# A change to a kernel

A Trainium2 kernel in Tile. Each change is traced through the code before it is run; then its result is given, and at the end why.

## The inputs

From the reference program:

~~~python
D_MODEL = 1024
BATCH = 1
SEQ = 512
DEPTH = 1
SSM_WIDTH = D_MODEL
SSM_GROUP = 16
SSM_GROUPS = SSM_WIDTH // SSM_GROUP
SSM_STATE = 64
SSM_CHUNK = 128
DT_MIN = 1e-3
DT_MAX = 1e-1
HEAD_DIM = 64
HEADS_PER_GROUP = D_MODEL // 128
DILATED_GROUPS = ((128, 1), (512, 4), (2048, 16))
N_DIL = len(DILATED_GROUPS)
ATTN_WIDTH = HEADS_PER_GROUP * HEAD_DIM
QKV_WIDTH = N_DIL * ATTN_WIDTH
ROPE_DIM = HEAD_DIM // 4
ROPE_THETA = 500000.0
Q_BLOCK = 128
NEG_INF = -1e30
EPS = 1e-6
SPLITS = (SSM_WIDTH, SSM_WIDTH, QKV_WIDTH, QKV_WIDTH, QKV_WIDTH, ATTN_WIDTH, D_MODEL, D_MODEL)
IN_WIDTH = sum(SPLITS)
kernel_name = "hybrid_s5_dilated_attn_gated_block"
~~~

The reference program's inputs, by name, type and shape:

~~~text
x: float32 [1, 512, 1024]
positions: int32 [1, 512]
norm_w: float32 [1, 1024]
w_in: float32 [1, 1024, 9216]
lam_re: float32 [1, 64, 64]
lam_im: float32 [1, 64, 64]
log_dt: float32 [1, 64]
b_re: float32 [1, 64, 64, 16]
b_im: float32 [1, 64, 64, 16]
c_re: float32 [1, 64, 16, 64]
c_im: float32 [1, 64, 16, 64]
d_skip: float32 [1, 1024]
w_glu: float32 [1, 1024, 1024]
q_norm_w: float32 [1, 3, 64]
k_norm_w: float32 [1, 3, 64]
w_ssm_out: float32 [1, 1024, 1024]
w_attn_out: float32 [1, 512, 1024]
w_o: float32 [1, 1024, 1024]
~~~

## The kernel

This version passes the check below. Parts that the changes do not touch are left out, as marked.

~~~python
import math
from contextlib import ExitStack
import numpy as np
import concourse.bass as bass
import concourse.tile as tile
from concourse import mybir
from concourse.masks import make_identity
from concourse._compat import with_exitstack
F32 = mybir.dt.float32
F32R = mybir.dt.float32r
I32 = mybir.dt.int32
AF = mybir.ActivationFunctionType
ALU = mybir.AluOpType
AX = mybir.AxisListType
PSUM = bass.MemoryType.PSUM
DRAM = bass.MemoryType.DRAM
P = 128
D = 1024
S = 512
KT = D // P
NB = S // P
G = 64
N = 64
Q = 16
T = 8
C = S // T
NJ = 8
NI = C // NJ
HD = 64
NP = 4
NG = 3
U0, ZS0, Q0, K0, V0, ZA0, RS0, RA0 = 0, 1024, 2048, 3584, 5120, 6656, 7168, 8192
EPS = 1e-6
BIG = 1e30
MAGIC = 12582912.0
# ... lines 36 to 38 left out
GELU_C = 0.7978845608028654
# ... lines 40 to 43 left out
PI_LO = float(np.nextafter(np.float32(math.pi), np.float32(0)))
INV_FREQ = [float(np.float32(np.float64(500000.0) ** np.float64(np.float32(-2.0 * i / 16.0)))) for i in range(8)]
@with_exitstack
def tile_hybrid_block(ctx: ExitStack, tc: tile.TileContext, x, positions, norm_w, w_in, lam_re, lam_im,
# ... lines 48 to 50 left out
    pe, act, dve, pool, sp = nc.tensor, nc.scalar, nc.vector, nc.gpsimd, nc.sync
    dbg = dbg or {}
    cst = ctx.enter_context(tc.tile_pool(name="cst", bufs=1))
    wp = ctx.enter_context(tc.tile_pool(name="wp", bufs=3))
    big = ctx.enter_context(tc.tile_pool(name="big", bufs=1))
    tmp = ctx.enter_context(tc.tile_pool(name="tmp", bufs=6))
    sml = ctx.enter_context(tc.tile_pool(name="sml", bufs=2))
    dram = ctx.enter_context(tc.tile_pool(name="dram", bufs=1, space=DRAM))
    ps_first = ExitStack()
    ps_p = ps_first.enter_context(tc.tile_pool(name="ps_p", bufs=3, space=PSUM))
    ps_g = ps_first.enter_context(tc.tile_pool(name="ps_g", bufs=5, space=PSUM))
    scr_t = big.tile([P, 4096], F32, name="scr", tag="s4")
    scr_o = [0]
    def scr(shape, dtype=F32):
        n = int(np.prod(shape[1:]))
        o = scr_o[0]
        scr_o[0] += n
        assert scr_o[0] <= 4096
        v = scr_t[0:shape[0], o:o + n]
        if len(shape) == 3:
            v = v.rearrange("p (a b) -> p a b", b=shape[2])
        elif len(shape) == 4:
            v = v.rearrange("p (a b c) -> p a b c", b=shape[2], c=shape[3])
        return v if dtype == F32 else v.bitcast(dtype)
    def bank(name):
        return ps_g.tile([P, 512], F32, name=name, tag="g")
    def t2k(name, dtype=F32):
        return tmp.tile([P, 512], dtype, name=name, tag="t2k")
    def split(hi, lo, src, scale=1.0, lo_eng=None):
        e = lo_eng or dve
        act.activation(hi, src, AF.Copy, scale=scale)
        if scale == 1.0:
            e.tensor_tensor(lo, src, hi.bitcast(F32), op=ALU.subtract)
        else:
            e.scalar_tensor_tensor(lo, src, scale, hi.bitcast(F32), op0=ALU.mult, op1=ALU.subtract)
    def rsqrt(y, v, shape, ta, tb, iters=3):
        dve.tensor_scalar(ta.bitcast(I32), v.bitcast(I32), 1, None, op0=ALU.logical_shift_right)
        dve.tensor_scalar(y.bitcast(I32), ta.bitcast(I32), -1.0, float(0x5F3759DF), op0=ALU.mult, op1=ALU.add)
        for _ in range(iters):
            dve.tensor_tensor(ta, y, y, op=ALU.mult)
            dve.scalar_tensor_tensor(tb, ta, -0.5, v, op0=ALU.mult, op1=ALU.mult)
            dve.scalar_tensor_tensor(y, tb, 1.5, y, op0=ALU.add, op1=ALU.mult)
    def mm3(o, lh, ll, rh, rl, first, last):
        pe.matmul(o, lh, rh, start=first, stop=False, skip_group_check=True)
        pe.matmul(o, lh, rl, start=False, stop=False, skip_group_check=True)
        pe.matmul(o, ll, rh, start=False, stop=last, skip_group_check=True)
# ... lines 97 to 99 left out
    def section(w, k0, k1, *cols):
        return [w[0][k0 * P:k1 * P, c:c + n] for c, n in cols]
    def cm_spec(w, c0, kts=KT):
        return (section(w, 0, kts, (c0, P)), kts, P)
    def tok_spec(w, *cols):
        return [(section(w, 4 * h, 4 * h + 4, *cols), 4, 256) for h in range(2)]
    def wide_spec(w, *cols):
        return [(section(w, 2 * h, 2 * h + 2, *cols), 2, 512) for h in range(4)]
# ... lines 108 to 120 left out
    def head(base, g, hp):
        return (base + g * 512 + hp * P, P)
# ... lines 123 to 137 left out
    def prefetch(n):
        while len(loaded) < min(n, len(plan)):
            loaded.append(load_w(*plan[len(loaded)]))
    def get_w():
        i = taken[0]
        taken[0] += 1
        prefetch(i + 1 + look)
        return loaded[i]
    def load_w(srcs, kts, cols):
        raw = wp.tile([P, kts, cols], F32, name="w_raw", tag="w_raw", bufs=2)
        w = cols // len(srcs)
        for i, s in enumerate(srcs):
            sp.dma_start(raw[:, :, i * w:(i + 1) * w], s.rearrange("(k p) c -> p k c", p=P))
        hi = wp.tile([P, kts, cols], F32R, name="w_hi", tag="w_hi")
        lo = wp.tile([P, kts, cols], F32R, name="w_lo", tag="w_lo")
        split(hi, lo, raw, lo_eng=lo_w[0])
        return hi, lo
    def cm_unit(rh, rl, kts=KT):
        hi, lo = get_w()
        ps = ps_p.tile([P, 512], F32, name="pj", tag="pj")
        for k in range(kts):
            mm3(ps, hi[:, k], lo[:, k], rh[:, k], rl[:, k], k == 0, k == kts - 1)
        return ps
    ident = cst.tile([P, P], F32, name="ident")
    make_identity(nc, ident)
    nw8 = big.tile([KT, P], F32, name="nw8", tag="s7a")
    act.dma_start(nw8, norm_w[0].rearrange("(k p) -> k p", p=P))
    nwc = cst.tile([P, KT], F32, name="nwc")
# ... lines 166 to 168 left out
    x_all = big.tile([P, NB, D], F32, name="x_all", tag="s3")
# ... lines 170 to 177 left out
    hT_hi = cst.tile([P, KT, S], F32R, name="hT_hi")
    hT_lo = cst.tile([P, KT, S], F32R, name="hT_lo")
# ... lines 180 to 184 left out
    junk = big.tile([P, D], F32, name="junk", tag="s6a")
# ... lines 186 to 209 left out
    if "hT" in dbg:
        sp.dma_start(dbg["hT"], hT_hi.bitcast(F32).rearrange("p k s -> p (k s)"))
    ud = dram.tile([8, Q, 8, T, C], F32, name="ud")
    Xs = big.tile([P, 2, NI, G // 2 * NJ], F32, name="Xs", tag="s2")
    Xsv = Xs.rearrange("p a i (g j) -> p a g j i", j=NJ)
    def load_u(j, Uj=None):
        if Uj is None:
            Uj = t2k("Uj")
        sp.dma_start(Uj, ud[j].rearrange("q g s c -> s q g c"))
        return Uj.rearrange("p (g c) -> p g c", g=8)
    def coef(dst, j, a1, a2, n0, n1, t, eng):
        n, ng = n1 - n0, dst.shape[1]
        sh = [P, ng, n, Q]
        gs = slice(ng * j, ng * j + ng)
        ar = AT[:, 0, gs, n0:n1].unsqueeze(3).broadcast_to(sh)
        ai = AT[:, 1, gs, n0:n1].unsqueeze(3).broadcast_to(sh)
        tv = t[:, 0:ng * n * Q].rearrange("p (g k q) -> p g k q", g=ng, k=n)
        dve.tensor_tensor(dst, a1.unsqueeze(2).broadcast_to(sh), ar, op=ALU.mult)
        eng.tensor_tensor(tv, a2.unsqueeze(2).broadcast_to(sh), ai, op=ALU.mult)
        dve.tensor_tensor(dst, dst, tv, op=ALU.add)
    def u_unit(j, ps=None):
        if ps is None:
            ps = cm_unit(hT_hi, hT_lo)
        uT = t2k("uT")
        act.copy(uT.rearrange("p (h r c) -> p r c h", h=2, r=4), ps.rearrange("p (r c h) -> p r c h", r=4, h=2))
        sp.dma_start(ud[j].rearrange("q g s c -> g q (s c)"), uT)
    def w_unit(j):
        ba = ab[j % 2][:, 0:8 * T * Q].rearrange("p (g k q) -> p g k q", g=8, k=T)
        g8 = slice(8 * j, 8 * j + 8)
        coef(ba, j, BB[:, g8], BB2[:, g8], 1, T + 1, ab[2], pool)
        W = big.tile([P, 8, P], F32, name="W", tag=("s6a", "s6b")[j % 2])
        for h in range(2):
            ps = bank("wps")
            for g in range(4):
                pe.transpose(ps[:, g * P:(g + 1) * P], ba[:, 4 * h + g].rearrange("p k q -> p (k q)"), ident)
            act.copy(W[:, 4 * h:4 * h + 4].rearrange("p g n -> p (g n)"), ps)
        return W
    def x_unit(j, W):
        Uj = load_u(j)
        ps = bank("xps")
        pv = ps.rearrange("p (a g c) -> p a g c", a=2, g=4)
        for g in range(8):
            for a in range(2):
                h = g % 2
                pe.matmul(pv[64 * h:64 * h + 64, a, g // 2, :], W[:, g, 64 * a:64 * a + 64], Uj[:, g, :],
                          start=True, stop=True, skip_group_check=True)
        for a in range(2):
            act.copy(Xsv[:, a, 4 * j:4 * j + 4], pv[:, a].rearrange("p g (j i) -> p g j i", j=NJ))
    first = [(get_w(), ps_p.tile([P, 512], F32, name="pj", tag="pj")) for _ in range(3)]
    for h in range(2):
        for (hi, lo), ps in first:
# ... lines 261 to 270 left out
    sp.dma_start(dt, log_dt.rearrange("o g -> g o"))
    def exp_exact(dst, src, shape, pfx):
        k = scr(shape)
        r = scr(shape)
# ... lines 275 to 288 left out
        dve.scalar_tensor_tensor(dst, dst, 1.0, m, op0=ALU.add, op1=ALU.mult)
        dve.tensor_tensor(dst, dst, pw2.bitcast(F32), op=ALU.mult)
# ... lines 291 to 300 left out
        act.activation(cs, r, AF.Sin, scale=0.5)
# ... lines 302 to 313 left out
    pw = big.tile([G, 2, 9, N], F32, name="pw", tag="s7a")
# ... lines 315 to 333 left out
    tq = big.tile([G, 2, 4, N], F32, name="tq", tag="s7b")
    for n in (1, 2, 4):
# ... lines 336 to 340 left out
        dve.tensor_tensor(tq[:, :, 0:n], a, bi_, op=ALU.mult)
        dve.tensor_tensor(o[:, 0], o[:, 0], tq[:, 1, 0:n], op=ALU.subtract)
        dve.tensor_tensor(o[:, 1], o[:, 1], tq[:, 0, 0:n], op=ALU.add)
    AT = cst.tile([P, 2, G, 9], F32, name="AT")
    fT = cst.tile([P, 2, G], F32, name="fT")
    pool.memset(AT[:, 0, :, 8:9], 1.0)
    pool.memset(AT[:, 1, :, 8:9], 0.0)
    for i in range(2):
        ps = bank("atp")
        for k in range(8):
            for h in range(2):
                pe.matmul(ps[64 * h:64 * h + 64, (7 - k) * G:(8 - k) * G], pw[:, i, k], ident[:G, :G], start=True, stop=True,
                          skip_group_check=True)
        act.copy(AT[:, i, :, 0:8], ps.rearrange("p (k g) -> p g k", k=8))
    ps = bank("ftp")
    for i in range(2):
        for h in range(2):
            pe.matmul(ps[64 * h:64 * h + 64, i * G:(i + 1) * G], pw[:, i, 8], ident[:G, :G], start=True, stop=True,
                      skip_group_check=True)
    act.copy(fT.rearrange("p a g -> p (a g)"), ps[:, 0:2 * G])
    A4 = cst.tile([P, 2, 2, G // 2], F32, name="A4")
    ATv = AT.rearrange("p a (g two) k -> p a two g k", two=2)
    for h in range(2):
        sl = slice(64 * h, 64 * h + 64)
        for i in range(2):
            pool.tensor_copy(A4[sl, i, i], ATv[sl, 0, h, :, 0])
        pool.tensor_copy(A4[sl, 1, 0], ATv[sl, 1, h, :, 0])
        pool.tensor_scalar(A4[sl, 0, 1], ATv[sl, 1, h, :, 0], -1.0, None, op0=ALU.mult)
    dd = big.tile([P, 4, G, Q], F32, name="dd", tag="s1")
    D1, D2, BB, BB2 = (dd[:, i] for i in range(4))
    bv = [b_re[0].rearrange("g n q -> n g q"), b_im[0].rearrange("g n q -> n g q")]
    sp.dma_start(D1[0:64], bv[0])
    sp.dma_start(D1[64:128], bv[1])
    sp.dma_start(D2[0:64], bv[1])
    sp.dma_start(D2[64:128], bv[0])
    pool.tensor_scalar(D2[0:64], D2[0:64], -1.0, None, op0=ALU.mult)
    nca = 8 * 9 * Q
    abt = big.tile([P, 4096], F32, name="ab", tag="s5")
    ab = [abt[:, i * nca:(i + 1) * nca] for i in range(3)]
    fr = fT[:, 0, :].unsqueeze(2).broadcast_to([P, G, Q])
    fi = fT[:, 1, :].unsqueeze(2).broadcast_to([P, G, Q])
    tbs = [t[:, 0:G * Q].rearrange("p (g q) -> p g q", g=G) for t in ab]
    pool.tensor_tensor(tbs[0], D2, fi, op=ALU.mult)
    dve.tensor_tensor(BB, D1, fr, op=ALU.mult)
    dve.tensor_tensor(BB, BB, tbs[0], op=ALU.add)
    pool.tensor_tensor(tbs[1], D1, fi, op=ALU.mult)
    dve.tensor_tensor(BB2, D2, fr, op=ALU.mult)
    dve.tensor_tensor(BB2, BB2, tbs[1], op=ALU.subtract)
    sgn = cst.tile([P, 1], F32, name="sgn")
    pool.memset(sgn[0:64], 1.0)
    pool.memset(sgn[64:128], -1.0)
    Ws = {}
    def wx(*js):
        for j in js:
            if j < 8:
                Ws[j] = w_unit(j)
            if j > 0:
                x_unit(j - 1, Ws.pop(j - 1))
# ... lines 399 to 401 left out
    sza = cst.tile([P, NP, S], F32, name="sza")
    gd = dram.tile([2, KT, P, S], F32, name="gd")
    def silu2(dst, ps):
        th = t2k("th")
        act.activation(th, ps, AF.Tanh, scale=0.5)
        dve.scalar_tensor_tensor(dst, th, 1.0, ps, op0=ALU.add, op1=ALU.mult)
    def za_unit(c):
        ps = cm_unit(hT_hi, hT_lo)
        silu2(sza[:, c], ps)
    def zs_unit(c):
        ps = cm_unit(hT_hi, hT_lo)
        z = t2k("z")
        silu2(z, ps)
        sp.dma_start(gd[0, c], z)
    def rs_unit(c):
        ps = cm_unit(hT_hi, hT_lo)
        th = t2k("th")
        act.activation(th, ps, AF.Tanh, scale=0.5)
        sp.dma_start(gd[1, c], th)
    rad = dram.tile([KT, P, S], F32, name="rad")
    def ra_unit(c):
        ps = cm_unit(hT_hi, hT_lo)
        th = t2k("th")
        act.activation(th, ps, AF.Tanh, scale=0.5)
        sp.dma_start(rad[c], th)
# ... lines 427 to 441 left out
    maskA = cst.tile([P, 2, P], F32, name="maskA")
    dve.tensor_scalar(maskA[:, 0], colt, rowt, BIG, op0=ALU.is_lt, op1=ALU.mult)
    dve.tensor_scalar(maskA[:, 1], colt, rowt, BIG, op0=ALU.is_gt, op1=ALU.mult)
    maskB = cst.tile([P, 2, P], F32, name="maskB")
# ... lines 446 to 462 left out
    wcol = cst.tile([P, NG, 2], F32, name="wcol")
    wps = bank("wcp")
    for g in range(NG):
        for a in range(2):
            wd = sml.tile([1, 2, HD], F32, name="wd", bufs=2)
# ... lines 468 to 473 left out
    tC = cst.tile([P, NG, NB, 2, 16], F32, name="tC")
    tS = cst.tile([P, NG, NB, 2, 16], F32, name="tS")
# ... lines 476 to 484 left out
    def tok_granule():
        pss = [ps_p.tile([P, 512], F32, name="pj", tag="pj") for _ in range(2)]
# ... lines 487 to 497 left out
    def v0_unit(hp, V):
        ps = cm_unit(hT_hi, hT_lo)
        vt = t2k("vt")
        act.copy(vt.rearrange("p (b r j) -> p r b j", r=4, b=4), ps.rearrange("p (r b j) -> p r b j", r=4, b=4))
        def finish():
            pt = bank("vtp")
            for b in range(NB):
                pe.transpose(pt[:, b * P:(b + 1) * P], vt[:, b * P:(b + 1) * P], ident)
            act.copy(V[:, 0].rearrange("p b c -> p (b c)"), pt)
        return finish
    def v_granule(hp, V):
        pss = tok_granule()
        for b in range(2):
            act.copy(V[:, 1:3, 2 * b:2 * b + 2], pss[b].rearrange("p (r g c) -> p g r c", r=2, g=2))
    def new_v():
        return big.tile([P, NG, NB, P], F32, name="V", tag="s6a")
    scn = big.tile([P, 4096], F32, name="scn", tag="s3")
    A4x = scn[:, 0:1024].rearrange("p (o a m) -> p o a m", o=2, a=2)
    tas = [scn[:, 1024 * i:1024 * i + 1024].rearrange("p (o a m) -> p o a m", o=2, a=2) for i in (1, 2)]
    E = scn[:, 3072:3584].rearrange("p (a m) -> p a m", a=2)
# ... lines 518 to 520 left out
    H = G // 2
# ... lines 522 to 535 left out
    def step(dst, prev, x):
        ta = tas[n_ta[0] % 2]
        n_ta[0] += 1
        dve.tensor_tensor(ta, prev.unsqueeze(1).broadcast_to([P, 2, 2, H * NJ]), A4x, op=ALU.mult)
        dve.tensor_tensor(dst, x, ta[:, :, 0], op=ALU.add)
        dve.tensor_tensor(dst, dst, ta[:, :, 1], op=ALU.add)
    Ev = E.rearrange("p a (g j) -> p a g j", j=NJ)
    def run_end(i):
        step(E, Xs[:, :, 0] if i == 1 else E, Xs[:, :, i])
    def run_carry(j):
        t = tas[0][:, :, :, 0:H]
        dve.tensor_tensor(t, Ev[:, :, :, j - 1].unsqueeze(1).broadcast_to([P, 2, 2, H]), A64, op=ALU.mult)
        cur = Ev[:, :, :, j]
        for i in range(2):
            dve.tensor_tensor(cur, cur, t[:, :, i], op=ALU.add)
    def run_first():
        ta = tas[1]
        dve.tensor_tensor(ta, E.unsqueeze(1).broadcast_to([P, 2, 2, H * NJ]), A4x, op=ALU.mult)
        tv = ta.rearrange("p o a (g j) -> p o a g j", j=NJ)
        xv_ = Xs[:, :, 0].rearrange("p a (g j) -> p a g j", j=NJ)
        for i in range(2):
            dve.tensor_tensor(xv_[:, :, :, 1:NJ], xv_[:, :, :, 1:NJ], tv[:, :, i, :, 0:NJ - 1], op=ALU.add)
    scan_work = [scan_tables]
    scan_work += [lambda i=i: run_end(i) for i in range(1, NI)]
    scan_work += [lambda j=j: run_carry(j) for j in range(1, NJ)]
    scan_work += [run_first]
    scan_work += [lambda i=i: step(Xs[:, :, i], Xs[:, :, i - 1], Xs[:, :, i]) for i in range(1, NI)]
    V = None
    fill = list(order)
    def filler():
        nonlocal V
        kind, c = fill.pop(0)
        if kind == "v0":
            V = new_v()
            v0_unit(0, V)()
        elif kind == "v":
            v_granule(0, V)
        else:
            {"za": za_unit, "zs": zs_unit, "rs": rs_unit, "ra": ra_unit}[kind](c)
# ... lines 575 to 577 left out
    gT_hi = big.tile([P, KT, S], F32R, name="gT_hi", tag="s3")
    gT_lo = big.tile([P, KT, S], F32R, name="gT_lo", tag="s4")
    Mb = [t.rearrange("p g q -> p (g q)").rearrange("p (g k) -> p g k", g=8) for t in (D1, D2, BB2)]
    for t in (D1, D2, BB2):
        pool.memset(t, 0.0)
    def ca_unit(j):
        cn = sml.tile([P, 2, P], F32, name="cn")
        rows = slice(j * P, (j + 1) * P)
        sp.dma_start(cn[:, 0, 0:64], c_re[0].rearrange("g p n -> (g p) n")[rows])
        sp.dma_start(cn[:, 0, 64:128], c_im[0].rearrange("g p n -> (g p) n")[rows])
        pool.tensor_copy(cn[:, 1, 0:64], cn[:, 0, 64:128])
        pool.tensor_copy(cn[:, 1, 64:128], cn[:, 0, 0:64])
        ps = bank("cps")
        for i in range(2):
            pe.transpose(ps[:, i * P:(i + 1) * P], cn[:, i], ident)
        p12 = sml.tile([P, 2, 8, Q], F32, name="p12")
        p12f = p12.rearrange("p a g q -> p a (g q)")
        dve.tensor_scalar(p12f[:, 0], ps[:, 0:P], sgn, None, op0=ALU.mult)
        act.activation(p12f[:, 1], ps[:, P:2 * P], AF.Copy, scale=-1.0)
        ca = ab[j % 3].rearrange("p (g k q) -> p g k q", g=8, k=9)
        for h in range(2):
            coef(ca[:, 4 * h:4 * h + 4], 2 * j + h, p12[:, 0, 4 * h:4 * h + 4], p12[:, 1, 4 * h:4 * h + 4], 0, 9,
                 abt[:, 3 * nca:], dve)
        dg = sml.tile([Q, 8, Q], F32, name="dg")
        sp.dma_start(dg.rearrange("q g p -> q (g p)"), d_skip[0:1, rows].to_broadcast([Q, P]))
        pool.tensor_tensor(dg, dg, ident[0:Q, 0:Q].unsqueeze(1).broadcast_to([Q, 8, Q]), op=ALU.mult)
        return ca, dg
    def m_unit(j, ca, dg):
        kt = big.tile([Q, 8, T, Q], F32, name="kt", tag=("s7a", "s7b")[j % 2])
        ps = bank("kps")
        for gg in range(8):
            a, b = gg % 4, gg // 4
            pe.matmul(ps[32 * a:32 * a + Q, b * P:(b + 1) * P], BB[:, 8 * j + gg, :], ca[:, gg, 1:9, :],
                      start=True, stop=True, skip_group_check=True, tile_position=(0, 32 * a))
        kv = kt.rearrange("q (b a) k p -> q a b (k p)", a=4)
        for a in range(4):
            act.copy(kv[:, a], ps[32 * a:32 * a + Q, 0:2 * P].rearrange("q (b m) -> q b m", b=2))
        pool.tensor_tensor(kt[:, :, T - 1, :], kt[:, :, T - 1, :], dg, op=ALU.add)
        M = Mb[j % 3]
        for t in range(T):
            pool.dma_start(M[Q * t:Q * t + Q, :, 0:P - Q * t], kt[:, :, t:].rearrange("q g k p -> q g (k p)"))
        return M
    def s_unit(j):
        o = 1024 + 8 * (C + 1) * (j % 2)
        Ss = uss[:, o:o + 8 * (C + 1)].rearrange("p (g c) -> p g c", g=8)
        pool.memset(Ss[:, :, 0:1], 0.0)
        Sv = Ss.rearrange("p (g two) c -> p two g c", two=2)
        for h in range(2):
            for a in range(2):
                act.copy(Sv[64 * a:64 * a + 64, h, :, 1:C + 1].rearrange("p g (j i) -> p g j i", j=NJ),
                         Xsv[64 * h:64 * h + 64, a, 4 * j:4 * j + 4])
        return Ss[:, :, 0:C]
    def y_unit(j, ca, M, Uj, Ss):
        ysb = t2k("ysb").rearrange("c (t m) -> c t m", t=4)
        ps = bank("yps")
        for g in range(8):
            o = [ps[64 - 64 * h:128 - 64 * h, g * C:(g + 1) * C] for h in range(2)]
            for h in range(2):
                pe.matmul(o[h], Uj[:, g, :], M[:, g, 64 * h:64 * h + 64], start=True, stop=False, skip_group_check=True)
            for h in range(2):
                pe.matmul(o[h], Ss[:, g, :], ca[:, g, 4 * h:4 * h + 4, :], start=False, stop=True,
                          skip_group_check=True)
        act.copy(ysb.rearrange("c t (g q) -> c g t q", q=Q), ps.rearrange("c (g t q) -> c g t q", g=8, t=4))
        return ysb
    def g_unit(j, ysb):
        yT = bank("yT")
        for r in range(NB):
            pe.transpose(yT[:, r * P:(r + 1) * P], ysb[:, NB - 1 - r], ident)
        yv = yT.rearrange("p (r h c) -> p r c h", h=2, r=4)
        s = t2k("gs")
        sv = s.rearrange("p (r c h) -> p r c h", r=4, h=2)
        act.copy(sv, yv)
        q = t2k("gq")
        act.activation(q, s, AF.Square, scale=math.sqrt(0.044715))
        dve.scalar_tensor_tensor(q, q, 1.0, s, op0=ALU.add, op1=ALU.mult)
        act.activation(q, q, AF.Tanh, scale=GELU_C)
        dve.scalar_tensor_tensor(q, q, 1.0, s, op0=ALU.add, op1=ALU.mult)
        split(gT_hi[:, j], gT_lo[:, j], q, scale=0.5)
    cas, dgs, Ms, Us, Ss_, ysbs = {}, {}, {}, {}, {}, {}
    for j in range(3):
        cas[j], dgs[j] = ca_unit(j)
# ... lines 659 to 665 left out
    uss = big.tile([P, 2 * 512 + 2 * 8 * (C + 1)], F32, name="uss", tag="s6b")
    for j in range(2):
        Us[j] = load_u(j, uss[:, 512 * (j % 2):512 * (j % 2) + 512])
    Ss_[0] = s_unit(0)
    for j in range(8):
# ... lines 671 to 673 left out
        ysbs[j] = y_unit(j, cas.pop(j), Ms.pop(j), Us.pop(j), Ss_.pop(j))
        if j + 3 < 8:
            cas[j + 3], dgs[j + 3] = ca_unit(j + 3)
        if j + 2 < 8:
            Us[j + 2] = load_u(j + 2, uss[:, 512 * (j % 2):512 * (j % 2) + 512])
        if j + 1 < 8:
            Ss_[j + 1] = s_unit(j + 1)
# ... lines 681 to 689 left out
    def wide_granule(th, tl, mid=None):
        pss = [ps_p.tile([P, 512], F32, name="pj", tag="pj") for _ in range(NB)]
        for kq in range(4):
            if mid:
                mid(kq)
            hi, lo = get_w()
            for r in range(NB):
                for k in range(2):
                    kk = 2 * kq + k
                    mm3(pss[r], th[:, kk, r * P:(r + 1) * P], tl[:, kk, r * P:(r + 1) * P], hi[:, k], lo[:, k],
                        kk == 0, kk == KT - 1)
        return pss
    def new_raw(i):
        return big.tile([P, NB, 256], F32, name="qraw", tag=("s7a", "s7b")[i])
    def qk_norm(gs, raws, sq):
        n = 4 * len(gs)
        v = sml.tile([P, 32], F32, name="qv", bufs=1)[:, 0:NB * n]
        rstd = sml.tile([P, 32], F32, name="qrstd", bufs=1)[:, 0:NB * n]
        qa = sml.tile([P, 32], F32, name="qa", bufs=1)[:, 0:NB * n]
        qb = sml.tile([P, 32], F32, name="qb", bufs=1)[:, 0:NB * n]
# ... lines 710 to 712 left out
        for i, (g, raw) in enumerate(zip(gs, raws)):
            rv = raw.rearrange("p r (h d) -> p r h d", h=4)
            dve.tensor_tensor(rv, rv, rs[:, :, 4 * i:4 * i + 4].unsqueeze(3).broadcast_to([P, NB, 4, HD]), op=ALU.mult)
            t1 = sml.tile([P, NB * 2, 2, 16], F32, name="rt1", bufs=1)
            t2 = sml.tile([P, NB * 2, 2, 16], F32, name="rt2", bufs=1)
# ... lines 718 to 742 left out
    def squares(sq, src):
        n = src.shape[1]
        s = t2k("qsq")
        act.activation(s[:, 0:n], src, AF.Square)
        sv = s[:, 0:n]
        sv = sv.rearrange("p (h d) -> p h d", d=HD) if len(sq.shape) == 2 else sv.rearrange("p (r h d) -> p r h d", r=2, d=HD)
        dve.tensor_reduce(sq, sv, AX.X, ALU.add)
    def qk_first(mid=None):
        pss = wide_granule(hT_hi, hT_lo, mid)
        raws = [new_raw(0), new_raw(1)]
        sq = sml.tile([P, NB, 8], F32, name="ssq")
        for r in range(NB):
            for i in range(2):
                act.copy(raws[i][:, r], pss[r][:, 256 * i:256 * i + 256])
            squares(sq[:, r], pss[r])
        qk_norm((0, 1), raws, sq)
        return raws
    def qk_second(hp, mid=None):
        pss = wide_granule(hT_hi, hT_lo, mid)
        raw = new_raw(0)
        V = new_v()
        sq = sml.tile([P, NB, 8], F32, name="ssq")[:, :, 0:4]
        for r in range(NB):
            act.copy(raw[:, r], pss[r][:, 0:256])
            squares(sq[:, r], pss[r][:, 0:256])
            act.copy(V[:, 1:3, r], pss[r][:, 256:512].rearrange("p (g c) -> p g c", g=2))
        qk_norm((2,), [raw], sq)
        return raw, V
    def qk_third(mid):
        pss = tok_granule()
        mid()
        raw = new_raw(0)
        sq = sml.tile([P, NB, 8], F32, name="ssq")[:, :, 0:4]
        for b in range(2):
            act.copy(raw[:, 2 * b:2 * b + 2].rearrange("p r c -> p (r c)"), pss[b])
            squares(sq[:, 2 * b:2 * b + 2], pss[b])
        qk_norm((2,), [raw], sq)
        return raw
    def scores(hp, QT, KA, KB):
        Pt = big.tile([P, 2, 2, NB, 256], F32, name="Pt", tag="s3")
        st = sml.tile([P, 2, 2, 2, NB], F32, name="st")
        def soft(h, kind, b, src):
            n0 = P if kind == 0 and b == 0 else 0
            o = Pt[:, h, kind, b, n0:256]
            nm = st[:, kind, 0, h, b:b + 1]
            dve.tensor_tensor_reduce(o, src[:, n0:256], (maskA_f, maskB_f)[kind][:, n0:256], 1.0, 3.0e38,
                                     ALU.add, ALU.min, nm)
            act.activation(o, o, AF.Exp, bias=nm, scale=-1.0, accum_out=st[:, kind, 1, h, b:b + 1])
# ... lines 791 to 814 left out
        sw = sml.tile([P, 2, 2, NB], F32, name="sw")
# ... lines 816 to 818 left out
        d = sml.tile([P, 2, 2, NB], F32, name="sd")
        nm = sml.tile([P, 2, NB], F32, name="snm")
        f = sml.tile([P, 2, 2, NB], F32, name="sf")
        lt = sml.tile([P, 2, NB], F32, name="slt")
# ... lines 823 to 830 left out
        dve.tensor_tensor(d, d, lt.unsqueeze(1).broadcast_to([P, 2, 2, NB]), op=ALU.mult)
        fb = sml.tile([P, 2, NB], F32, name="sfb")
# ... lines 833 to 843 left out
    def values(hp, Pt, V):
        ot = ps_o.tile([P, 512], F32, name="ot", tag="o")
        ov = ot.rearrange("d (r b j) -> d b r j", r=4, b=4)
        pend = []
        def pv(kind, bb, pts):
            for i in range(2):
                b = 2 * bb + i
# ... lines 851 to 888 left out
        at = t2k("at")
# ... lines 890 to 892 left out
    ps_p = ctx.enter_context(tc.tile_pool(name="ps_p2", bufs=4, space=PSUM))
    ps_g = ctx.enter_context(tc.tile_pool(name="ps_g2", bufs=3, space=PSUM))
    ps_o = ctx.enter_context(tc.tile_pool(name="ps_o", bufs=1, space=PSUM))
    yT_hi = big.tile([P, KT, S], F32R, name="yT_hi", tag="s1")
    yT_lo = big.tile([P, KT, S], F32R, name="yT_lo", tag="s2")
# ... lines 898 to 900 left out
        gs = t2k("gsum")
        pool.tensor_tensor(gs, gT_hi[:, c].bitcast(F32), gT_lo[:, c].bitcast(F32), op=ALU.add)
        pool.tensor_tensor(z, z, gs, op=ALU.mult)
        ps = cm_unit(gT_hi, gT_lo)
        th = t2k("gth")
        act.activation(th, ps, AF.Tanh, scale=0.5)
        dve.scalar_tensor_tensor(th, th, 1.0, z, op0=ALU.add, op1=ALU.mult)
        split(yT_hi[:, c], yT_lo[:, c], th, scale=0.25)
    m1 = big.tile([P, KT, S], F32, name="m1", tag="s5")
# ... lines 910 to 912 left out
        ps = cm_unit(yT_hi, yT_lo)
# ... lines 914 to 916 left out
    qkp = [big.tile([P, 4096], F32R, name="qkp", tag=t) for t in ("s1", "s2")]
    QT = [t[:, 0:1536].rearrange("p (g s) -> p g s", g=NG) for t in qkp]
    KA = [t[:, 1536:2048] for t in qkp]
    KB = [t[:, 2048:4096].rearrange("p (g h s) -> p g h s", g=2, h=2) for t in qkp]
# ... lines 921 to 927 left out
    QK = (QT, KA, KB)
    ptb = big.tile([P, 4, 512], F32, name="ptb", tag="s6b")
    PT = [ptb[:, i] for i in range(4)]
    aT = big.tile([P, 2, NP, S], F32R, name="aT", tag="s4")
    raws = qk_first()
    def turns():
        for g in range(2):
            qk_turn(g, raws[g], *QK)
# ... lines 936 to 938 left out
    for hp in range(NP):
        Pt = scores(hp, *QK)
        if hp < NP - 1:
            raws = qk_first()
            def mid(kq):
                if kq in (1, 2):
                    qk_turn(kq - 1, raws[kq - 1], *QK)
                if kq == 3:
                    values(hp, Pt, V)
            raw, V_next = qk_second(hp + 1, mid)
            V = V_next
# ... lines 950 to 960 left out
    mT_hi = big.tile([P, KT, S], F32R, name="mT_hi", tag="s1")
    mT_lo = big.tile([P, KT, S], F32R, name="mT_lo", tag="s2")
    for cc in range(KT // 2):
        hi, lo = get_w()
        for c2 in range(2):
# ... lines 966 to 968 left out
            ps = ps_p.tile([P, 512], F32, name="pj", tag="pj")
# ... lines 970 to 975 left out
    xr = big.tile([P, NB, D], F32, name="xr", tag="s3")
# ... lines 977 to 985 left out
_INS = ["x", "positions", "norm_w", "w_in", "lam_re", "lam_im", "log_dt", "b_re", "b_im", "c_re", "c_im",
        "d_skip", "w_glu", "q_norm_w", "k_norm_w", "w_ssm_out", "w_attn_out", "w_o"]
_OUTS = [((1, 512, 1024), "float32")]
def kernel(**inputs):
# ... lines 990 to 996 left out
    for name in _INS:
        a = _np.ascontiguousarray(inputs[name])
        arrays[f"in_{name}_dram"] = a
        args.append(nc.dram_tensor(f"in_{name}_dram", a.shape, _mybir.dt.from_np(a.dtype), kind="ExternalInput").ap())
    for i, (shape, dtype) in enumerate(_OUTS):
        dt = _mybir.dt.from_np(_np.dtype(dtype))
        args.append(nc.dram_tensor(f"out_{i}_dram", shape, dt, kind="ExternalOutput").ap())
# ... lines 1004 to 1009 left out
~~~

## The check

Each version is built for the chip and then run in the instruction-level simulator with its race detector on. The run must end, and the outputs must be finite and agree with the reference within bounds. A version can fail by a data race, a semaphore race, a deadlock, NaN or inf, wrong values, a read of memory that it has not written, or a refusal by the build. The simulator fills memory that was never written with NaN and refuses most reads of bytes that still belong to an earlier tile. Tile gives a tile its slot at its first write; tiles of one tag take their slots in the order in which the code first writes them, while other ready work may be reordered; a deadlock over slots is found when the kernel is built. The race detector takes semaphore waits and drains, with what follows from them, as order. Queue order serves between TensorE's matmuls and transposes, except in the row-tile case below; on another engine it does not order a compute instruction's write after an earlier compute instruction's read, whatever the distance. It also counts as data races, when nothing orders them, two engines on one PSUM bank and 32-partition quadrant, reads included; two matmuls from different row tiles of one tiling mode into one bank and quadrant; and two Pool instructions in which different Q7 cores both read or both write the same 16 partitions, the cores being counted from each operand's start partition. A wait on an engine's compute instruction covers its earlier compute instructions. Most reads of SBUF or PSUM bytes last written under another tensor's name are refused, padding included.

## Change 1, to the kernel above

~~~diff
--- before.py
+++ after.py
@@ -210,17 +210,17 @@
     if "hT" in dbg:
         sp.dma_start(dbg["hT"], hT_hi.bitcast(F32).rearrange("p k s -> p (k s)"))
     ud = dram.tile([8, Q, 8, T, C], F32, name="ud")
-    Xs = big.tile([P, 2, NI, G // 2 * NJ], F32, name="Xs", tag="s2")
-    Xsv = Xs.rearrange("p a i (g j) -> p a g j i", j=NJ)
+    Xs = big.tile([P, 2, G // 2, NI, NJ], F32, name="Xs", tag="s2")
+    Xsv = Xs.rearrange("p a g i j -> p a g (i j)")
     def load_u(j, Uj=None):
         if Uj is None:
             Uj = t2k("Uj")
         sp.dma_start(Uj, ud[j].rearrange("q g s c -> s q g c"))
         return Uj.rearrange("p (g c) -> p g c", g=8)
-    def coef(dst, j, a1, a2, n0, n1, t, eng):
+    def coef(dst, p0, a1, a2, n0, n1, t, eng):
         n, ng = n1 - n0, dst.shape[1]
         sh = [P, ng, n, Q]
-        gs = slice(ng * j, ng * j + ng)
+        gs = slice(p0, p0 + ng)
         ar = AT[:, 0, gs, n0:n1].unsqueeze(3).broadcast_to(sh)
         ai = AT[:, 1, gs, n0:n1].unsqueeze(3).broadcast_to(sh)
         tv = t[:, 0:ng * n * Q].rearrange("p (g k q) -> p g k q", g=ng, k=n)
@@ -231,30 +231,32 @@
         if ps is None:
             ps = cm_unit(hT_hi, hT_lo)
         uT = t2k("uT")
-        act.copy(uT.rearrange("p (h r c) -> p r c h", h=2, r=4), ps.rearrange("p (r c h) -> p r c h", r=4, h=2))
+        act.copy(uT.rearrange("p (h r i j) -> p r j i h", h=2, r=4, i=NI), ps.rearrange("p (r j i h) -> p r j i h", r=4, h=2, i=NI))
         sp.dma_start(ud[j].rearrange("q g s c -> g q (s c)"), uT)
     def w_unit(j):
-        ba = ab[j % 2][:, 0:8 * T * Q].rearrange("p (g k q) -> p g k q", g=8, k=T)
-        g8 = slice(8 * j, 8 * j + 8)
-        coef(ba, j, BB[:, g8], BB2[:, g8], 1, T + 1, ab[2], pool)
+        ba = ab[j % 2][:, 0:8 * T * Q].rearrange("p (a g k q) -> p a g k q", a=2, g=4, k=T)
+        p4 = slice(4 * j, 4 * j + 4)
+        for a in range(2):
+            coef(ba[:, a], 4 * j, BB[:, 1 + a, p4], BB[:, a, p4], 1, T + 1, ab[2][:, 512 * a:], pool)
         W = big.tile([P, 8, P], F32, name="W", tag=("s6a", "s6b")[j % 2])
         for h in range(2):
             ps = bank("wps")
             for g in range(4):
-                pe.transpose(ps[:, g * P:(g + 1) * P], ba[:, 4 * h + g].rearrange("p k q -> p (k q)"), ident)
+                pe.transpose(ps[:, g * P:(g + 1) * P], ba[:, h, g].rearrange("p k q -> p (k q)"), ident)
             act.copy(W[:, 4 * h:4 * h + 4].rearrange("p g n -> p (g n)"), ps)
         return W
     def x_unit(j, W):
         Uj = load_u(j)
         ps = bank("xps")
         pv = ps.rearrange("p (a g c) -> p a g c", a=2, g=4)
-        for g in range(8):
+        for g in range(4):
             for a in range(2):
-                h = g % 2
-                pe.matmul(pv[64 * h:64 * h + 64, a, g // 2, :], W[:, g, 64 * a:64 * a + 64], Uj[:, g, :],
-                          start=True, stop=True, skip_group_check=True)
+                for h in range(2):
+                    pe.matmul(pv[64 * h:64 * h + 64, a, g, :], W[:, 4 * a + g, 64 * h:64 * h + 64], Uj[:, 2 * g + h, :],
+                              start=True, stop=True, skip_group_check=True)
         for a in range(2):
-            act.copy(Xsv[:, a, 4 * j:4 * j + 4], pv[:, a].rearrange("p g (j i) -> p g j i", j=NJ))
+            act.copy(Xsv[:, a, 4 * j:4 * j + 4, NJ:C], pv[:, a, :, 0:C - NJ])
+            act.copy(Xsv[:, a, 4 * j:4 * j + 4, 0:NJ], pv[:, a, :, C - NJ:C])
     first = [(get_w(), ps_p.tile([P, 512], F32, name="pj", tag="pj")) for _ in range(3)]
     for h in range(2):
         for (hi, lo), ps in first:
@@ -341,54 +343,48 @@
         dve.tensor_tensor(tq[:, :, 0:n], a, bi_, op=ALU.mult)
         dve.tensor_tensor(o[:, 0], o[:, 0], tq[:, 1, 0:n], op=ALU.subtract)
         dve.tensor_tensor(o[:, 1], o[:, 1], tq[:, 0, 0:n], op=ALU.add)
-    AT = cst.tile([P, 2, G, 9], F32, name="AT")
-    fT = cst.tile([P, 2, G], F32, name="fT")
+    H = G // 2
+    AT = cst.tile([P, 2, H, 9], F32, name="AT")
+    fT = cst.tile([P, 2, H], F32, name="fT")
     pool.memset(AT[:, 0, :, 8:9], 1.0)
     pool.memset(AT[:, 1, :, 8:9], 0.0)
+    idg = ident[:G, :G].rearrange("p (m two) -> p two m", two=2)
+    ps = bank("atp")
     for i in range(2):
-        ps = bank("atp")
         for k in range(8):
             for h in range(2):
-                pe.matmul(ps[64 * h:64 * h + 64, (7 - k) * G:(8 - k) * G], pw[:, i, k], ident[:G, :G], start=True, stop=True,
+                o = i * 8 * H + (7 - k) * H
+                pe.matmul(ps[64 * h:64 * h + 64, o:o + H], pw[:, i, k], idg[:, h], start=True, stop=True,
                           skip_group_check=True)
-        act.copy(AT[:, i, :, 0:8], ps.rearrange("p (k g) -> p g k", k=8))
+        act.copy(AT[:, i, :, 0:8], ps[:, i * 8 * H:(i + 1) * 8 * H].rearrange("p (k g) -> p g k", k=8))
     ps = bank("ftp")
     for i in range(2):
         for h in range(2):
-            pe.matmul(ps[64 * h:64 * h + 64, i * G:(i + 1) * G], pw[:, i, 8], ident[:G, :G], start=True, stop=True,
+            pe.matmul(ps[64 * h:64 * h + 64, i * H:(i + 1) * H], pw[:, i, 8], idg[:, h], start=True, stop=True,
                       skip_group_check=True)
-    act.copy(fT.rearrange("p a g -> p (a g)"), ps[:, 0:2 * G])
-    A4 = cst.tile([P, 2, 2, G // 2], F32, name="A4")
-    ATv = AT.rearrange("p a (g two) k -> p a two g k", two=2)
+    act.copy(fT.rearrange("p a g -> p (a g)"), ps[:, 0:2 * H])
+    A4 = cst.tile([P, 2, 2, H], F32, name="A4")
+    for i in range(2):
+        pool.tensor_copy(A4[:, i, i], AT[:, 0, :, 0])
+    pool.tensor_copy(A4[:, 1, 0], AT[:, 1, :, 0])
+    pool.tensor_scalar(A4[:, 0, 1], AT[:, 1, :, 0], -1.0, None, op0=ALU.mult)
+    dd = big.tile([P, 4096], F32, name="dd", tag="s1")
+    D1 = dd[:, 0:1024].rearrange("p (a g q) -> p a g q", a=2, g=H)
+    BB = dd[:, 2560:4096].rearrange("p (a g q) -> p a g q", a=3, g=H)
+    bv = [b[0].rearrange("(m two) n q -> two n m q", two=2) for b in (b_re, b_im)]
     for h in range(2):
-        sl = slice(64 * h, 64 * h + 64)
-        for i in range(2):
-            pool.tensor_copy(A4[sl, i, i], ATv[sl, 0, h, :, 0])
-        pool.tensor_copy(A4[sl, 1, 0], ATv[sl, 1, h, :, 0])
-        pool.tensor_scalar(A4[sl, 0, 1], ATv[sl, 1, h, :, 0], -1.0, None, op0=ALU.mult)
-    dd = big.tile([P, 4, G, Q], F32, name="dd", tag="s1")
-    D1, D2, BB, BB2 = (dd[:, i] for i in range(4))
-    bv = [b_re[0].rearrange("g n q -> n g q"), b_im[0].rearrange("g n q -> n g q")]
-    sp.dma_start(D1[0:64], bv[0])
-    sp.dma_start(D1[64:128], bv[1])
-    sp.dma_start(D2[0:64], bv[1])
-    sp.dma_start(D2[64:128], bv[0])
-    pool.tensor_scalar(D2[0:64], D2[0:64], -1.0, None, op0=ALU.mult)
+        for a in range(2):
+            sp.dma_start(D1[64 * h:64 * h + 64, a], bv[a][h])
     nca = 8 * 9 * Q
     abt = big.tile([P, 4096], F32, name="ab", tag="s5")
     ab = [abt[:, i * nca:(i + 1) * nca] for i in range(3)]
-    fr = fT[:, 0, :].unsqueeze(2).broadcast_to([P, G, Q])
-    fi = fT[:, 1, :].unsqueeze(2).broadcast_to([P, G, Q])
-    tbs = [t[:, 0:G * Q].rearrange("p (g q) -> p g q", g=G) for t in ab]
-    pool.tensor_tensor(tbs[0], D2, fi, op=ALU.mult)
-    dve.tensor_tensor(BB, D1, fr, op=ALU.mult)
-    dve.tensor_tensor(BB, BB, tbs[0], op=ALU.add)
-    pool.tensor_tensor(tbs[1], D1, fi, op=ALU.mult)
-    dve.tensor_tensor(BB2, D2, fr, op=ALU.mult)
-    dve.tensor_tensor(BB2, BB2, tbs[1], op=ALU.subtract)
-    sgn = cst.tile([P, 1], F32, name="sgn")
-    pool.memset(sgn[0:64], 1.0)
-    pool.memset(sgn[64:128], -1.0)
+    fr, fi = (fT[:, i:i + 1, :].unsqueeze(3).broadcast_to([P, 2, H, Q]) for i in range(2))
+    tb = ab[0][:, 0:1024].rearrange("p (a g q) -> p a g q", a=2, g=H)
+    pool.tensor_tensor(tb, D1, fi, op=ALU.mult)
+    dve.tensor_tensor(BB[:, 1:3], D1, fr, op=ALU.mult)
+    dve.tensor_tensor(BB[:, 2], BB[:, 2], tb[:, 0], op=ALU.add)
+    dve.tensor_tensor(BB[:, 1], BB[:, 1], tb[:, 1], op=ALU.subtract)
+    act.activation(BB[:, 0], BB[:, 2], AF.Copy, scale=-1.0)
     Ws = {}
     def wx(*js):
         for j in js:
@@ -536,12 +532,16 @@
     def step(dst, prev, x):
         ta = tas[n_ta[0] % 2]
         n_ta[0] += 1
-        dve.tensor_tensor(ta, prev.unsqueeze(1).broadcast_to([P, 2, 2, H * NJ]), A4x, op=ALU.mult)
-        dve.tensor_tensor(dst, x, ta[:, :, 0], op=ALU.add)
-        dve.tensor_tensor(dst, dst, ta[:, :, 1], op=ALU.add)
+        sh = [P, 2, 2 * H, NJ]
+        dve.tensor_tensor(ta.rearrange("p o a (g j) -> p o (a g) j", j=NJ),
+                          prev.rearrange("p a g j -> p (a g) j").unsqueeze(1).broadcast_to(sh),
+                          A4x.rearrange("p o a (g j) -> p o (a g) j", j=NJ), op=ALU.mult)
+        tv = ta.rearrange("p o a (g j) -> p o a g j", j=NJ)
+        dve.tensor_tensor(dst, x, tv[:, :, 0], op=ALU.add)
+        dve.tensor_tensor(dst, dst, tv[:, :, 1], op=ALU.add)
     Ev = E.rearrange("p a (g j) -> p a g j", j=NJ)
     def run_end(i):
-        step(E, Xs[:, :, 0] if i == 1 else E, Xs[:, :, i])
+        step(Ev, Xs[:, :, :, 1] if i == 1 else Ev, Xs[:, :, :, (i + 1) % NI])
     def run_carry(j):
         t = tas[0][:, :, :, 0:H]
         dve.tensor_tensor(t, Ev[:, :, :, j - 1].unsqueeze(1).broadcast_to([P, 2, 2, H]), A64, op=ALU.mult)
@@ -549,17 +549,14 @@
         for i in range(2):
             dve.tensor_tensor(cur, cur, t[:, :, i], op=ALU.add)
     def run_first():
-        ta = tas[1]
-        dve.tensor_tensor(ta, E.unsqueeze(1).broadcast_to([P, 2, 2, H * NJ]), A4x, op=ALU.mult)
-        tv = ta.rearrange("p o a (g j) -> p o a g j", j=NJ)
-        xv_ = Xs[:, :, 0].rearrange("p a (g j) -> p a g j", j=NJ)
-        for i in range(2):
-            dve.tensor_tensor(xv_[:, :, :, 1:NJ], xv_[:, :, :, 1:NJ], tv[:, :, i, :, 0:NJ - 1], op=ALU.add)
+        S0 = Xs[:, :, :, 0]
+        dve.tensor_copy(S0[:, :, :, 1:NJ], Ev[:, :, :, 0:NJ - 1])
+        dve.memset(S0[:, :, :, 0:1], 0.0)
     scan_work = [scan_tables]
     scan_work += [lambda i=i: run_end(i) for i in range(1, NI)]
     scan_work += [lambda j=j: run_carry(j) for j in range(1, NJ)]
     scan_work += [run_first]
-    scan_work += [lambda i=i: step(Xs[:, :, i], Xs[:, :, i - 1], Xs[:, :, i]) for i in range(1, NI)]
+    scan_work += [lambda i=i: step(Xs[:, :, :, i], Xs[:, :, :, i - 1], Xs[:, :, :, i]) for i in range(1, NI)]
     V = None
     fill = list(order)
     def filler():
@@ -577,27 +574,28 @@
         wx(*js)
     gT_hi = big.tile([P, KT, S], F32R, name="gT_hi", tag="s3")
     gT_lo = big.tile([P, KT, S], F32R, name="gT_lo", tag="s4")
-    Mb = [t.rearrange("p g q -> p (g q)").rearrange("p (g k) -> p g k", g=8) for t in (D1, D2, BB2)]
-    for t in (D1, D2, BB2):
-        pool.memset(t, 0.0)
+    Mb = [dd[:, o:o + 1024].rearrange("p (g k) -> p g k", g=8) for o in (0, 1024, 2048)]
+    for M in Mb:
+        pool.memset(M, 0.0)
+    idp = ident.rearrange("p (m two q) -> p two m q", two=2, q=Q)
     def ca_unit(j):
-        cn = sml.tile([P, 2, P], F32, name="cn")
+        cn = sml.tile([P, P], F32, name="cn")
         rows = slice(j * P, (j + 1) * P)
-        sp.dma_start(cn[:, 0, 0:64], c_re[0].rearrange("g p n -> (g p) n")[rows])
-        sp.dma_start(cn[:, 0, 64:128], c_im[0].rearrange("g p n -> (g p) n")[rows])
-        pool.tensor_copy(cn[:, 1, 0:64], cn[:, 0, 64:128])
-        pool.tensor_copy(cn[:, 1, 64:128], cn[:, 0, 0:64])
+        sp.dma_start(cn[:, 0:64], c_re[0].rearrange("g p n -> (g p) n")[rows])
+        sp.dma_start(cn[:, 64:128], c_im[0].rearrange("g p n -> (g p) n")[rows])
         ps = bank("cps")
-        for i in range(2):
-            pe.transpose(ps[:, i * P:(i + 1) * P], cn[:, i], ident)
-        p12 = sml.tile([P, 2, 8, Q], F32, name="p12")
-        p12f = p12.rearrange("p a g q -> p a (g q)")
-        dve.tensor_scalar(p12f[:, 0], ps[:, 0:P], sgn, None, op0=ALU.mult)
-        act.activation(p12f[:, 1], ps[:, P:2 * P], AF.Copy, scale=-1.0)
-        ca = ab[j % 3].rearrange("p (g k q) -> p g k q", g=8, k=9)
-        for h in range(2):
-            coef(ca[:, 4 * h:4 * h + 4], 2 * j + h, p12[:, 0, 4 * h:4 * h + 4], p12[:, 1, 4 * h:4 * h + 4], 0, 9,
-                 abt[:, 3 * nca:], dve)
+        for i in range(3):
+            a = i % 2
+            for h in range(2):
+                pe.matmul(ps[64 * h:64 * h + 64, 64 * i:64 * i + 64], cn[:, 64 * a:64 * a + 64], idp[:, h],
+                          start=True, stop=True, skip_group_check=True)
+        p3 = sml.tile([P, 3, 4, Q], F32, name="p3")
+        p3f = p3.rearrange("p a g q -> p (a g q)")
+        act.copy(p3f[:, 0:64], ps[:, 0:64])
+        act.activation(p3f[:, 64:192], ps[:, 64:192], AF.Copy, scale=-1.0)
+        ca = ab[j % 3].rearrange("p (a g k q) -> p a g k q", a=2, g=4, k=9)
+        for a in range(2):
+            coef(ca[:, a], 4 * j, p3[:, a], p3[:, a + 1], 0, 9, abt[:, 3 * nca:], dve)
         dg = sml.tile([Q, 8, Q], F32, name="dg")
         sp.dma_start(dg.rearrange("q g p -> q (g p)"), d_skip[0:1, rows].to_broadcast([Q, P]))
         pool.tensor_tensor(dg, dg, ident[0:Q, 0:Q].unsqueeze(1).broadcast_to([Q, 8, Q]), op=ALU.mult)
@@ -605,10 +603,12 @@
     def m_unit(j, ca, dg):
         kt = big.tile([Q, 8, T, Q], F32, name="kt", tag=("s7a", "s7b")[j % 2])
         ps = bank("kps")
-        for gg in range(8):
-            a, b = gg % 4, gg // 4
-            pe.matmul(ps[32 * a:32 * a + Q, b * P:(b + 1) * P], BB[:, 8 * j + gg, :], ca[:, gg, 1:9, :],
-                      start=True, stop=True, skip_group_check=True, tile_position=(0, 32 * a))
+        for c in range(2):
+            for gg in range(8):
+                a, b, h, m = gg % 4, gg // 4, gg % 2, gg // 2
+                sl = slice(64 * h, 64 * h + 64)
+                pe.matmul(ps[32 * a:32 * a + Q, b * P:(b + 1) * P], BB[sl, 1 + c, 4 * j + m, :], ca[sl, c, m, 1:9, :],
+                          start=c == 0, stop=c == 1, skip_group_check=True, tile_position=(64 * h, 32 * a))
         kv = kt.rearrange("q (b a) k p -> q a b (k p)", a=4)
         for a in range(4):
             act.copy(kv[:, a], ps[32 * a:32 * a + Q, 0:2 * P].rearrange("q (b m) -> q b m", b=2))
@@ -617,35 +617,30 @@
         for t in range(T):
             pool.dma_start(M[Q * t:Q * t + Q, :, 0:P - Q * t], kt[:, :, t:].rearrange("q g k p -> q g (k p)"))
         return M
-    def s_unit(j):
-        o = 1024 + 8 * (C + 1) * (j % 2)
-        Ss = uss[:, o:o + 8 * (C + 1)].rearrange("p (g c) -> p g c", g=8)
-        pool.memset(Ss[:, :, 0:1], 0.0)
-        Sv = Ss.rearrange("p (g two) c -> p two g c", two=2)
-        for h in range(2):
-            for a in range(2):
-                act.copy(Sv[64 * a:64 * a + 64, h, :, 1:C + 1].rearrange("p g (j i) -> p g j i", j=NJ),
-                         Xsv[64 * h:64 * h + 64, a, 4 * j:4 * j + 4])
-        return Ss[:, :, 0:C]
-    def y_unit(j, ca, M, Uj, Ss):
+    def y_unit(j, ca, M, Uj):
         ysb = t2k("ysb").rearrange("c (t m) -> c t m", t=4)
         ps = bank("yps")
-        for g in range(8):
-            o = [ps[64 - 64 * h:128 - 64 * h, g * C:(g + 1) * C] for h in range(2)]
+        for m in range(4):
+            o = [[ps[64 - 64 * f:128 - 64 * f, (2 * m + h) * C:(2 * m + h + 1) * C] for f in range(2)] for h in range(2)]
             for h in range(2):
-                pe.matmul(o[h], Uj[:, g, :], M[:, g, 64 * h:64 * h + 64], start=True, stop=False, skip_group_check=True)
-            for h in range(2):
-                pe.matmul(o[h], Ss[:, g, :], ca[:, g, 4 * h:4 * h + 4, :], start=False, stop=True,
-                          skip_group_check=True)
+                for f in range(2):
+                    pe.matmul(o[h][f], Uj[:, 2 * m + h, :], M[:, 2 * m + h, 64 * f:64 * f + 64], start=True, stop=False,
+                              skip_group_check=True)
+            for a in range(2):
+                for f in range(2):
+                    for h in range(2):
+                        sl = slice(64 * h, 64 * h + 64)
+                        pe.matmul(o[h][f], Xsv[sl, a, 4 * j + m], ca[sl, a, m, 4 * f:4 * f + 4, :], start=False,
+                                  stop=a == 1, skip_group_check=True)
         act.copy(ysb.rearrange("c t (g q) -> c g t q", q=Q), ps.rearrange("c (g t q) -> c g t q", g=8, t=4))
         return ysb
     def g_unit(j, ysb):
         yT = bank("yT")
         for r in range(NB):
             pe.transpose(yT[:, r * P:(r + 1) * P], ysb[:, NB - 1 - r], ident)
-        yv = yT.rearrange("p (r h c) -> p r c h", h=2, r=4)
+        yv = yT.rearrange("p (r h i j) -> p r j i h", h=2, r=4, i=NI)
         s = t2k("gs")
-        sv = s.rearrange("p (r c h) -> p r c h", r=4, h=2)
+        sv = s.rearrange("p (r j i h) -> p r j i h", r=4, h=2, i=NI)
         act.copy(sv, yv)
         q = t2k("gq")
         act.activation(q, s, AF.Square, scale=math.sqrt(0.044715))
@@ -653,7 +648,7 @@
         act.activation(q, q, AF.Tanh, scale=GELU_C)
         dve.scalar_tensor_tensor(q, q, 1.0, s, op0=ALU.add, op1=ALU.mult)
         split(gT_hi[:, j], gT_lo[:, j], q, scale=0.5)
-    cas, dgs, Ms, Us, Ss_, ysbs = {}, {}, {}, {}, {}, {}
+    cas, dgs, Ms, Us, ysbs = {}, {}, {}, {}, {}
     for j in range(3):
         cas[j], dgs[j] = ca_unit(j)
         if j < 2:
@@ -663,21 +658,18 @@
         filler()
         for f in scan_work[i * len(scan_work) // n_scan:(i + 1) * len(scan_work) // n_scan]:
             f()
-    uss = big.tile([P, 2 * 512 + 2 * 8 * (C + 1)], F32, name="uss", tag="s6b")
+    uss = big.tile([P, 2 * 512], F32, name="uss", tag="s6b")
     for j in range(2):
         Us[j] = load_u(j, uss[:, 512 * (j % 2):512 * (j % 2) + 512])
-    Ss_[0] = s_unit(0)
     for j in range(8):
         if j + 2 < 8:
             Ms[j + 2] = m_unit(j + 2, cas[j + 2], dgs[j + 2])
         filler()
-        ysbs[j] = y_unit(j, cas.pop(j), Ms.pop(j), Us.pop(j), Ss_.pop(j))
+        ysbs[j] = y_unit(j, cas.pop(j), Ms.pop(j), Us.pop(j))
         if j + 3 < 8:
             cas[j + 3], dgs[j + 3] = ca_unit(j + 3)
         if j + 2 < 8:
             Us[j + 2] = load_u(j + 2, uss[:, 512 * (j % 2):512 * (j % 2) + 512])
-        if j + 1 < 8:
-            Ss_[j + 1] = s_unit(j + 1)
         if j > 0:
             g_unit(j - 1, ysbs.pop(j - 1))
     if fill:
~~~

### Trace

1. Hunks in order.
   - `Xs` (tag s2) becomes [P, 2, 32, 8, 8], and `Xsv` merges (i j). `coef` takes a start pair `p0`.
   - `u_unit` permutes columns to (i j). `w_unit` and `x_unit` work on group pairs, parity h on partition halves. `x_unit` stores its result shifted by NJ.
   - `AT`, `fT` and `A4` shrink to H = 32 pairs. `idg` is a strided identity, and one bank "atp" replaces two.
   - `dd` becomes flat 4096 with `D1` at 0:1024 and `BB` at 2560:4096. `sgn` and `D2` go.
   - `step`, `run_end` and `run_first` use the new layout.
   - `Mb` are slices 0, 1024 and 2048. `ca_unit` uses `idp`, three column blocks and `p3`.
   - `m_unit` accumulates two matmuls per group with K = 64. `s_unit` goes. `y_unit` reads `Xsv` halves directly.
   - `g_unit` undoes the permutation. `uss` shrinks to 1024 columns.

2. Column order. Does the permutation agree end to end? Source column c = 8j+i goes to c' = 8i+j in `uT`, and `ud` carries c'. `g_unit` reads "(r h i j)" and writes "(r j i h)", the inverse. The new `act.copy` patterns have four free dims. The Trainium skill describes an operand as `step_elem`/`num_elem` pairs in a 4-D layout with partitions apart, so four fit by that description. It gives no separate limit for ACTIVATE, so a small doubt stays.

3. Scan. `x_unit` puts pv columns 0:56 into 8:64 and 56:64 into 0:8, so slot i+1 holds x_i and slot 0 holds x_7.
   - i = 1: `run_end(1)` starts from slot 1 (x_0) and adds slot 2 (x_1).
   - i = 4 adds slot 5, which is x_4.
   - i = 7: (7+1)%8 = 0 adds x_7.
   - `run_first` overwrites slot 0 only afterwards, with the ends of j-1 and zero for j = 0. Then slot 1 = A·slot 0 + x_0, up to slot 7 with x_6.
   Each slot holds the state before its chunk, which is what `y_unit` needs. `prev.rearrange("p a g j -> p (a g) j")` merges because the a step 2048 equals 32·64. DVE operands keep three free dims. `scan_tables` is partly left out, but it reads `A4`, whose shape [P, 2, 2, 32] is kept.

4. Coefficients. `BB[:,1]` = re·fr − im·fi, `BB[:,2]` = im·fr + re·fi, `BB[:,0]` = −`BB[:,2]`. `w_unit` with a = 0 uses BB1·Ar + BB0·Ai, the real part. With a = 1 it uses BB2·Ar + BB1·Ai, the imaginary part. The temporaries `ab[2][:,0:512]` and `[512:1024]` lie inside 1152. All three `BB` planes are written before `w_unit`. `p3` = (re, −im, −re), so `ca` = (Re, −Im). These are consistent.

5. Storage. `Mb[2]` covers 2048:3072 and overlaps `BB[:,0]` at 2560:3072. Is that plane read later? `m_unit` reads only `1 + c`, so planes 1 and 2 at 3072:4096. The memset follows the last printed `wx`, and Tile orders it after those readers. This closes. "atp" uses 2·8·32 = 512 columns, one bank, with each matmul complete by itself, so bit clears do no harm there. Its contraction always starts at partition 0, giving one row tile.

6. `x_unit`: `W[:, 4*a+g, 64h:64h+64]` has 128 rows, so a full row span. Outputs differ in partition half by h, and every group is start and stop. No conflict. `ca_unit` likewise contracts over 128 partitions, and blocks i = 0, 1, 2 yield re, im, re at columns 0, 64, 128. It closes.

7. `m_unit` row tiles. gg = 0..7 gives a = gg%4 and h = gg%2, so quadrant a always sees h = a%2: quadrants 0 and 2 from rows 0, quadrants 1 and 3 from rows 64. Do two row tiles share a bank and quadrant? They do not: gg and gg+4 have the same h. On this point `m_unit` is clean.

8. `m_unit` written bits. The loop has c outside. At c = 0, gg = 0: start, quadrant 0, columns 0:128, bits set. At c = 0, gg = 4: start, quadrant 0 of the same bank, columns 128:256. The Trainium skill's PSUM page says a `first_mm` clears the bits of the whole 2 KiB bank over the quadrants written. So the bits of columns 0:128 are gone. At c = 1, gg = 0, start=False finds them clear and overwrites, and the `BB[:,1]` product is lost. gg = 4 at c = 1 still adds. For gg 0..3 the kernel taps would hold only −Im·Im parts: finite, wrong values, on every schedule.

9. `y_unit` row tiles. Output `o[h][f]` is `ps[64-64f:128-64f, (2m+h)*64 : ...]`. All 8·64 = 512 columns make one bank. For m = 0, a = 0, f = 0:
   - h = 0: `Xsv[0:64, 0, 4j]` against `ca[0:64...]`, row tile 0, output partitions 64:128, columns 0:64.
   - h = 1: `Xsv[64:128, ...]`, row tile 64, output partitions 64:128, columns 64:128.
   Is this the conflict the check names? Both use 64-row by 64-column tiles, so one tiling mode. They sit in the same bank and the same quadrants 2 and 3, from different row tiles, back to back. The skill's PSUM page says such writes can run at once and raise the collision, with software left to order them. Queue order does not serve across row tiles. No line between them waits; both are TensorE writes of one tile with nothing on another engine between. At f = 1 the same happens on quadrants 0 and 1. A middle trip (m = 2, columns 256:384) and the last (m = 3, columns 384:512) repeat it. The disjoint columns do not help, since the rule goes by bank and quadrant.

10. `y_unit` bits, briefly. h = 0, f = 0 starts columns 0:64, then h = 1, f = 0 starts columns 64:128 on the same quadrants and clears the former bits. The later a = 0 matmul into `o[0][f]` overwrites the `M` product. This is another value fault. The old code finished each g before starting the next, which kept it sound.

11. Removed `s_unit`: its copies ordered `Xs` before `y_unit`. Now the matmuls read `Xs` directly after DVE writes, which Tile tracks as dependencies. `scan_work` is run out before the y loop. It closes. `uss` at 1024 columns covers both `Us` slots of 512.

12. Weighing. The written-bit faults in steps 8 and 10 are certain, but they appear only when outputs are compared at the end. The row-tile conflict of step 9 is also certain on every schedule and is met while the race detector runs, ahead of the comparison. The four-dim ScalarE copy is a minor build doubt. The forecast is a data race in `y_unit` on bank "yps".

Verdict before the run: it fails with a data race (chance of passing: 2 in 100).

### Result

The version failed with a data race.

~~~text
PsumBankConflict: PSUM bank conflict (core 0): PE WRITE(yps_1953) and the earlier PE WRITE(yps_1953) both use PSUM bank 4, partitions 64-95, and nothing orders them: the earlier instruction is PE instruction #1074 and engine PE is only synchronized with PE instructions through #1043. PSUM collision: two Tensor Engine matmuls from different row tiles (stationary operands at SBUF partitions 0 and 64, tiling mode 64x64) write the same PSUM bank quadrant (partitions 64-127 and 64-127) without ordering. The PE array runs different row tiles of one tiling mode concurrently; on trn2 this is NRT error 1004 (PSUM_COLLISION) at 4 or more fp32 columns per matmul and silently wrong sums at 1-2 columns.
Prior Instruction I-1958 :  PE Matmult wait:S[DVE_49]>=315 out=[dt.float32@yps_1953_set+32768:[[512, 64], [1, 64]]] in=[dt.float32@ab_523_set:[[4096, 64], [1, 64]], dt.float32@Xs_215_set:[[4096, 64], [1, 64]]] start_tensor_calc=False stop_tensor_calc=False tile_size=(64, 64) tile_position=(0, 64) 
Current Instruction I-1959 :  PE Matmult out=[dt.float32@yps_1953_set+32832:[[512, 64], [1, 64]]] in=[dt.float32@ab_523_set+262144:[[4096, 64], [1, 64]], dt.float32@Xs_215_set+262144:[[4096, 64], [1, 64]]] start_tensor_calc=False stop_tensor_calc=False tile_size=(64, 64) tile_position=(64, 64) 
~~~

## Trying a fix

Step 9 found it: I-1958 is h = 0 (row tile 0), I-1959 is h = 1 (row tile 64), both 64x64, at "yps" columns 0 and 64 on partitions 64-127. Each parity needs its own bank, which also cures step 10; step 8 needs `m_unit`'s loops swapped.

~~~diff
--- before.py
+++ after.py
@@ -604,6 +604,6 @@
         kt = big.tile([Q, 8, T, Q], F32, name="kt", tag=("s7a", "s7b")[j % 2])
         ps = bank("kps")
-        for c in range(2):
-            for gg in range(8):
+        for gg in range(8):
+            for c in range(2):
                 a, b, h, m = gg % 4, gg // 4, gg % 2, gg // 2
                 sl = slice(64 * h, 64 * h + 64)
@@ -620,7 +620,7 @@
     def y_unit(j, ca, M, Uj):
         ysb = t2k("ysb").rearrange("c (t m) -> c t m", t=4)
-        ps = bank("yps")
+        pss = [bank("yps") for _ in range(2)]
         for m in range(4):
-            o = [[ps[64 - 64 * f:128 - 64 * f, (2 * m + h) * C:(2 * m + h + 1) * C] for f in range(2)] for h in range(2)]
+            o = [[pss[h][64 - 64 * f:128 - 64 * f, m * C:(m + 1) * C] for f in range(2)] for h in range(2)]
             for h in range(2):
                 for f in range(2):
@@ -633,5 +633,7 @@
                         pe.matmul(o[h][f], Xsv[sl, a, 4 * j + m], ca[sl, a, m, 4 * f:4 * f + 4, :], start=False,
                                   stop=a == 1, skip_group_check=True)
-        act.copy(ysb.rearrange("c t (g q) -> c g t q", q=Q), ps.rearrange("c (g t q) -> c g t q", g=8, t=4))
+        yv = ysb.rearrange("c t (m two q) -> c two m t q", two=2, q=Q)
+        for h in range(2):
+            act.copy(yv[:, h], pss[h][:, 0:4 * C].rearrange("c (m t q) -> c m t q", m=4, t=4))
         return ysb
     def g_unit(j, ysb):
~~~

Row tiles 0 and 64 now write different banks, and every start clears only finished columns: in `y_unit` three matmuls close each group before the next `m`, in `m_unit` two. `y_unit` holds two of the five "g" slots, filled in order and freed by its two copies, so no deadlock is expected. Full-row `M` matmuls still share banks with 64-row ones, but in another tiling mode. The main risk left is a value fault that the race hid. Chance of passing: 88 in 100.

The patched version passed the check.

The run confirms that the patched version builds, shows no race and agrees with the reference; it was not run on a chip. The patch cures the race by giving each row tile its own bank, and adds no wait between the two row tiles. It gives up a second "g" slot and the single evacuating copy. The swapped loops in `m_unit` were not tested alone, so the need for them rests on the written-bits rule.

## Why change 1 failed

The deciding rule is in the message and on the Trainium skill's PSUM page: different row tiles of one tiling mode may not write one bank and quadrant at the same time, and software must order them. Before the change, `Ss[:, g, :]` was contracted over all 128 partitions, so there was one row tile. A chip would be harmed: error 1004, by the message, at 4 or more columns, and these matmuls write 64.

The trace in hindsight. The forecast was right. Step 9 decided it by naming the pair m = 0, a = 0, f = 0. One item of step 1 is false: `A4` does not shrink, since its last dimension was already `G // 2` = 32, as step 3 says when it calls the shape kept. The forecast does not rest on it.

The doubt of steps 2 and 12 about four free dims in the ScalarE copy is settled for the build, since the program was built and run. Step 7's finding that `m_unit` has no row-tile conflict fits the patched version, which keeps the same mapping of h to quadrant and passed.

The written-bit faults of steps 8 and 10 follow from the skill's rule, but no run compared a version that still had them. The patched version has neither: c is now inner in `m_unit`, and in `y_unit` each sum in a bank and quadrant ends before the next m starts there. Step 3 leaned on `scan_tables`, partly left out; the agreement of the outputs now supports it.

To carry over. When a full 128-row contraction is split into two 64-row ones, check that matmuls starting at SBUF partitions 0 and 64 never write the same PSUM bank and quadrant unordered, even at disjoint columns. Then check that no later start clears the bits of a sum still open there.
